# A change to a kernel

A Trainium2 kernel in raw Bass. Each change is traced through the code before it is run; then its result is given, and at the end why.

## The inputs

From the reference program:

~~~python
D_MODEL = 1024
BATCH = 1
SEQ = 256
DEPTH = 1
RET_HEADS = 8
RET_DK = 64
RET_DV = 128
RET_CHUNK = 128
ROPE_BASE = 10000.0
SB_HEADS = 8
SB_DH = 64
SB_BLOCK = 128
PEER_HEADS = 8
N_KEYS = 128
N_EXPERTS = N_KEYS * N_KEYS
PEER_TOPK = 16
PEER_DKEY = 256
PEER_CHUNK = 128
EPS = 1e-6
RET_QK = RET_HEADS * RET_DK
RET_V = RET_HEADS * RET_DV
SB_W = SB_HEADS * SB_DH
IN_SIZES = (RET_QK, RET_QK, RET_V, RET_V, SB_W, SB_W, SB_W, D_MODEL, D_MODEL)
IN_WIDTH = sum(IN_SIZES)
DEPTH_2 = 2
CHUNK = 64
N_MIXERS = 2
N_A_LAYERS = (DEPTH_2 + 1) // 2
N_B_LAYERS = DEPTH_2 // 2
SGU_CHUNK = 2 * CHUNK
SGU_HALF = D_MODEL
SGU_GROUPS = 16
SGU_GROUP_DIM = SGU_HALF // SGU_GROUPS
RWKV_HEAD_DIM = 64
RWKV_HEADS = D_MODEL // RWKV_HEAD_DIM
DECAY_LORA = 64
AAA_LORA = 64
GATE_LORA = 160
GN_EPS = 64e-5
N_SHIFT_MIX = 6
FFN_DIM = 2816
CONV_WIDTH = 3
RMS_EPS = 1e-6
_drawn_inputs = setup_inputs
def setup_inputs(seed=0):
    out = dict(first_inputs(seed))
    for name, value in second_inputs(seed + 1).items():
        if name != "x":
            out[name + "_2"] = value
    return out
def setup_inputs(seed=0):
    import zlib
    import numpy as np
    out = dict(_drawn_inputs(seed))
    spreads = {}
    factors = {'ret_k_norm': 2.995,
     'ret_group_norm': 2.78,
     'sb_q_norm': 3.978,
     'sb_k_norm': 4.257,
     'sgu_b_in_2': 3.666,
     'sgu_g_v_2': 5.213,
     'rwkv_w1_2': 8.0,
     'rwkv_w2_2': 8.0,
     'rwkv_a0_2': 3.331,
     'rwkv_a1_2': 8.0,
     'rwkv_a2_2': 8.0,
     'rwkv_k_k_2': 3.266,
     'rwkv_ln_w_2': 3.01,
     'rwkv_ln_b_2': 7.784,
     'ffn_conv_b_2': 3.216}
    for name, (base, spread) in spreads.items():
        noise = np.random.default_rng([zlib.crc32(name.encode()), seed]).standard_normal(out[name].shape)
        drawn = base * np.exp(spread * noise) if base else spread * noise
        out[name] = __import__('jax').numpy.asarray(drawn.astype(out[name].dtype))
    for name, factor in factors.items():
        out[name] = (out[name] * factor).astype(out[name].dtype)
    return out
~~~

## The kernel

This version passes the check below. Parts that the changes do not touch are left out, as marked.

~~~python
import numpy as np
import concourse.bass as bass
from concourse import mybir
P = 128
D = 1024
KT = D // P
SEQ = 256
TC = SEQ // P
HEADS = 8
DK = 64
DV = 128
N_KEYS = 128
# ... lines 13 to 30 left out
RQ, RK, RV, SQ, SK, SV, RG, GA, GB = 0, 512, 1024, 2048, 2560, 3072, 3584, 4608, 5632
PROJ_W = 6656
CONST_PARTS = [("ident", 128), ("ones", 128), ("iota", 128), ("decay", HEADS * 256), ("cos", 64), ("sin", 64), ("stick_neg", 128),
# ... lines 34 to 39 left out
CONST_W = _at
# ... lines 41 to 66 left out
ROWS_RING = 8
# ... lines 68 to 89 left out
def build(nc, d_x, d_const, d_param, d_rows, d_ring, d_k12, d_u, d_v, d_up, d_down, d_brow, d_final, d_out, upto=99):
    plan = BankPlan()
    sems = {}
    def S(name):
        if name not in sems:
            sems[name] = nc.alloc_semaphore(name)
        return sems[name]
    base = (nc.sbuf_base + 31) // 32 * 32
    total = (nc.sbuf_base + nc.sbuf_bytes_remaining - base) // 4
    def view(name, at, shape, dt=F32):
        return nc.alloc_sbuf_tensor_at(name, [P] + list(shape), dt, offset=base + 4 * at)
# ... lines 101 to 109 left out
    const = keep("const", [CONST_W])
    param = keep("param", [PARAM_W])
    K12_AT = at
# ... lines 113 to 123 left out
    RING_AT = at
    SLOT_W = 2 * UNIT_W
    raw_at = [RING_AT + UNIT_W * n for n in range(RAW_SLOTS)]
    unit_raw = [view(f"unit_raw{n}", w, [UNIT_W]) for n, w in enumerate(raw_at)]
    unit_lo = [view(f"unit_lo{n}", w, [UNIT_W], F32R) for n, w in enumerate(raw_at)]
# ... lines 129 to 135 left out
    def C(name):
        a, w = CONST_AT[name]
        return const[:, a:a + w]
# ... lines 139 to 141 left out
    ident = C("ident")
    decay = C("decay").rearrange("p (h i) -> p h i", h=HEADS)
    cos, sin = (C(n).rearrange("p (c f) -> p c f", c=TC) for n in ("cos", "sin"))
# ... lines 145 to 157 left out
    assert a + 2048 <= total
# ... lines 159 to 168 left out
    sc = view("sc", a, [TC, 16, N_KEYS])
# ... lines 170 to 178 left out
    best = view("best", a, [TC, HEADS, TOPK])
    a += 256
    pos = view("pos", a, [TC, SLOTS], U32)
    a += 256
    pos12 = view("pos12", a, [2, TC, SLOTS], U32)
    a += 512
    pos12f = view("pos12f", a, [2, TC, SLOTS])
    a += 512
    pick = view("pick", a, [3, TC, SLOTS])
    a += 768
    HALF_TILES = N_KEYS // 2
    HALF_ROUND = HALF_TILES // ROWS_RING
    EXP_ROUND, PICK_ROUND = 6, 7
    table = view("table", RING_AT, [N_KEYS, SEQ])
    U_AT = RING_AT + N_KEYS * SEQ
    assert RING_AT + HALF_TILES * SEQ == ARENA_AT and a <= U_AT
    rows_at = [U_AT + D * i for i in range(ROWS_RING - 1)] + [EXTRA_AT]
    assert U_AT + D * (ROWS_RING - 1) <= total
    rows_raw = [view(f"rows_raw{i}", w, [D]) for i, w in enumerate(rows_at)]
    rows_lo = [view(f"rows_lo{i}", w, [D], F32R) for i, w in enumerate(rows_at)]
    rows_hi = [view(f"rows_hi{i}", XN_AT + D * i, [D], F32R) for i in range(2)]
    rows_hi_f = [t[:, :].bitcast(F32) for t in rows_hi]
    x_lo = view("x_lo", DECAY_AT, [KT, SEQ], F32R)
    keys2_weightT = view("keys2_weightT", EXTRA_AT + D, [2, SEQ])
# ... lines 203 to 211 stand in the diff
    b_v = view("b_v", BROW_AT, [D])
    b_s = view("b_s", BROW_AT + 1024, [8, P])
    ln_w = view("ln_w", BROW_AT + 2048, [PAIRS, DK])
    ln_b = view("ln_b", BROW_AT + 2560, [PAIRS, DK])
    uT = view("uT", ARENA_AT, [KT, SEQ])
    vv = view("vv", ARENA_AT + 2048, [TC, D])
    yT = view("yT", ARENA_AT + 4096, [KT, SEQ])
    y_lo = view("y_lo", ARENA_AT + 4096, [KT, SEQ], F32R)
    y_hi = view("y_hi", ARENA_AT + 6144, [KT, SEQ], F32R)
    x_lo_sgu = view("x_lo_sgu", ARENA_AT + 10240, [KT, SEQ], F32R)
    sq_junk = view("sq_junk", ARENA_AT + 6144, [TC, D])
    ws = view("ws", ARENA_AT + 8192, [16, P])
    acc = view("acc", ARENA_AT, [2, 4, SEQ])
    gate = view("gate", ARENA_AT + 2048, [2, 2, SEQ])
    h_raw = [view(f"h_raw{i}", ARENA_AT + 3072 + 512 * i, [2, SEQ]) for i in range(2)]
    h_lo = [view(f"h_lo{i}", ARENA_AT + 3072 + 512 * i, [2, SEQ], F32R) for i in range(2)]
    h_hi = [view(f"h_hi{i}", ARENA_AT + 4096 + 512 * i, [2, SEQ], F32R) for i in range(2)]
    xf_lo = view("xf_lo", ARENA_AT + 6144, [KT, SEQ], F32R)
    HALF_UP = 2048
    first_slots = [[(SLOT_OF[UNIT_AT[n]] + 4) % RAW_SLOTS, SLOT_OF[UNIT_AT[n]]] for n in ("SOUT", "WO")]
    up_slots = [f + [n for n in range(4) if n not in f] for f in first_slots]
    assert first_slots == [[2, 3], [0, 1]]
    up_tensors = lambda name, dt: [[[view(f"{name}{l}{i}{v}", raw_at[up_slots[l][2 * i + v]], [KT, 256], dt) for v in range(2)] for i in range(2)] for l in range(2)]
    up_raw, up_lo = up_tensors("up_raw", F32), up_tensors("up_lo", F32R)
    up_hi = [[view(f"up_hi{i}{v}", ARENA_AT + 8192 + SLOT_W * i + HALF_UP * v, [KT, 256], F32R) for v in range(2)] for i in range(2)]
    down_at = [RING_AT + SLOT_W * (2 + i) for i in range(2)]
    down_raw = [view(f"down_raw{i}", w, [2, D]) for i, w in enumerate(down_at)]
    down_lo = [view(f"down_lo{i}", w, [2, D], F32R) for i, w in enumerate(down_at)]
    down_hi = [view(f"down_hi{i}", w + 2 * D, [2, D], F32R) for i, w in enumerate(down_at)]
# ... lines 241 to 249 left out
    rT, kT, sgT, aaT, gT = (unit(n, 3 + i) for i, n in enumerate(("rT", "kT", "sgT", "aaT", "gT")))
# ... lines 251 to 261 left out
    def twice(name, at_, i):
        return [view(f"{name}{n}", w, [PAIRS, P]) for n, w in enumerate((at_, spare_at[i]))]
# ... lines 264 to 267 left out
    m_xd, m_yd, m_ex, m_x2, m_y2, m_x4, m_y4 = (
        view(n, kslot[i], [PAIRS, P]) for i, n in enumerate(("m_xd", "m_yd", "m_ex", "m_x2", "m_y2", "m_x4", "m_y4")))
# ... lines 270 to 287 left out
    PS = [nc.alloc_psum_tensor(f"bank{b}", [P, 512], F32) for b in range(8)]
    filled = [S(f"bank{b}_filled") for b in range(8)]
    drained = [S(f"bank{b}_drained") for b in range(8)]
# ... lines 291 to 297 left out
    def wait_filled(eng, name):
        b, k = plan.at[name]
        eng.wait_ge(filled[b], k + 1)
        return PS[b]
# ... lines 302 to 315 left out
    def bc(ap, shape):
        return ap.to_broadcast([P] + list(shape))
    with nc.Block() as block:
        @block.tensor
        def _(pe):
            mm = nc.tensor.matmul
            def fill(name):
# ... lines 323 to 325 left out
                return PS[b]
# ... lines 327 to 423 left out
            def stick_sums(half):
                pe.wait_ge(S("softplus_ready"), half + 1)
                for h in range(4):
                    o = fill(("cum", 4 * half + h))
                    mm(o[:, 0:256], C("from_on"), SP[:, h, 0:256], start=True, stop=False)
                    mm(o[:, 128:256], C("ones"), SP[:, h, 256:384], start=False, stop=True)
                    full(("cum", 4 * half + h), mm(o[:, 256:384], C("from_on"), SP[:, h, 256:384], start=True, stop=True))
# ... lines 431 to 513 left out
                pe.wait_ge(drained[b], used)
            def hidden(t, q, first):
                o = PS[q % 4][:, 0:SEQ]
                if not (first and q < 4):
                    pe.wait_ge(S("hidden_used"), t - 3)
                pe.wait_ge(S("u_hi_ready"), t + 1)
                hi, lo = (w.rearrange("p (k e) -> p k e", k=KT) for w in (rows_hi[q % 2][:, :], rows_lo[q][:, :]))
                for k in range(KT):
                    mm(o, hi[:, k, :], x_hi[:, k, :], start=k == 0, stop=False)
                    mm(o, hi[:, k, :], x_lo[:, k, :], start=False, stop=False)
                pe.wait_ge(S("u_lo_ready"), t + 1)
                for k in range(KT):
                    m = mm(o, lo[:, k, :], x_hi[:, k, :], start=False, stop=k == KT - 1)
                m.then_inc(S("hidden_filled"), 1)
            def hidden_round(i, first=False):
                for q in range(ROWS_RING):
                    hidden(i * ROWS_RING + q, q, first)
            hidden_round(0, True)
            with pe.Fori(1, PICK_ROUND) as i:
                hidden_round(i)
            plan.next = 4
            for c in range(TC):
                pe.wait_ge(S("pick_ready"), c + 1)
                o = fill(("pk", c))
                for j in range(3):
                    t = nc.tensor.transpose(o[:, j * P:(j + 1) * P], pick[:, j, c, :], ident)
# ... lines 540 to 557 stand in the diff
            if upto < 4:
                return
            def output(t, q, first=False, last=False):
                banks = [(c, h, PS[4 + 2 * c + h][:, :]) for c in range(TC) for h in range(2)]
                rows_of = lambda w, h: w[:, h * 512:(h + 1) * 512]
                tokens = lambda w, c: w[:, c * P:(c + 1) * P]
                pe.wait_ge(S("a_hi_ready"), t + 1)
                for c, h, o in banks:
                    mm(o, tokens(a_hi[q % 2], c), rows_of(rows_hi[q % 2], h), start=first, stop=False, skip_group_check=True)
# ... lines 567 to 592 stand in the diff
            pe.wait_ge(S("experts_added"), 4)
            for j in range(2):
                rows("sv", UNIT_AT["SV"] + 2 * j, j, x_hi, x_lo_sgu, arrived=norm_arrived(2) if j == 0 else None)
            for b in range(4):
                cols("su", UNIT_AT["SU"] + b, b, x_hi, x_lo_sgu)
            release[UNIT_AT["WS"]] = (S("ws_ready"), 1)
            pe.wait_ge(S("vv_ready"), 2)
            pe.wait_ge(S("ws_ready"), 1)
            for b in range(4):
                o = fill(("sp", b))
                for m in range(2):
                    for par in range(2):
                        g = 2 * (2 * b + m) + par
                        for c in range(TC):
                            t = mm(o[DK * par:DK * par + DK, m * SEQ + c * P:m * SEQ + (c + 1) * P], vv[:, c, g * DK:(g + 1) * DK],
                                   ws[:, g, :], start=True, stop=True)
                full(("sp", b), t)
            def y_arrived(k):
                pe.wait_ge(S("y_hi_ready"), k // 2 + 1)
                pe.wait_ge(S("y_lo_ready"), k // 2 + 1)
            for j in range(2):
                rows("so", UNIT_AT["SOUT"] + 2 * j, j, y_hi, y_lo, arrived=None if j else y_arrived)
            if upto < 6:
                return
            def feed_forward(l):
# ... lines 618 to 621 left out
                def up(n, s, reuse):
                    if reuse is not None:
                        pe.wait_ge(S("up_used"), reuse)
                    for v in range(2):
                        pe.wait_ge(S(f"up_hi{v}_ready"), n + (base_ + 1))
                        for m in range(2):
                            o = PS[2 * s + v][:, m * SEQ:(m + 1) * SEQ]
# ... lines 629 to 638 left out
                def down(n, s, first=False, last=False):
                    pe.wait_ge(S("h_hi_ready"), n + (base_ + 1))
                    pe.wait_ge(S("down_hi_ready"), n + (base_ + 1))
                    for part, (h, w) in enumerate(((h_hi, down_hi), (h_lo, down_hi), (h_hi, down_lo))):
                        if part:
                            pe.wait_ge(S("h_lo_ready" if part == 1 else "down_lo_ready"), n + (base_ + 1))
                        for m in range(2):
                            for c in range(TC):
                                for b in range(2):
                                    t = mm(PS[4 + 2 * c + b][:, :], h[s][:, m, c * P:(c + 1) * P], w[s][:, m, b * 512:(b + 1) * 512],
                                           start=first and part == 0 and m == 0, stop=last and part == 2 and m == 1, skip_group_check=True)
# ... lines 650 to 652 left out
                down(0, 0, first=True)
                up(2, 0, base_ + 1)
                down(1, 1)
                with pe.Fori(1, FBLOCKS // 2) as i:
# ... lines 657 to 660 left out
                down(FBLOCKS - 1, 0, last=True)
# ... lines 662 to 673 left out
            for n, name in enumerate(("r", "k")):
# ... lines 675 to 677 left out
            for x, name in enumerate(("lw", "la")):
# ... lines 679 to 684 left out
            for x, (name, after) in enumerate((("w2", "lw"), ("a2", "la"))):
# ... lines 686 to 695 left out
            for b in range(4):
                o = fill(("kn", b))
                full(("kn", b), mm(o[:, :], C("head_ones"), ssT[:, 2 * b:2 * b + 2, :], start=True, stop=True))
# ... lines 699 to 766 left out
            def step_out(c):
                s = c % 2
                wait_drained(pe, ("u", c))
                if c < NRC - 1:
                    o = fill(("ds", c))
# ... lines 772 to 775 left out
                    full(("ds", c), t)
# ... lines 777 to 783 left out
            for c in range(NRC):
# ... lines 785 to 794 left out
                for p in range(PAIRS):
                    t = mm(o[:, p:p + 1], bd_n[:, p, :], C("ones")[:, 0:1], start=True, stop=True)
# ... lines 797 to 843 left out
        def _(sp):
# ... lines 845 to 856 left out
            sp.dma_start(k12[:, :, :], d_k12).then_inc(S("k12_loaded"), 16)
            last = {1: UNIT_AT["BRET"], 2: UNIT_AT["WQ"]}.get(upto, UNIT_AT["SV"])
            for n in range(3, last):
                load(n)
            if upto >= 3:
                for j in range(2):
                    for c in range(TC):
                        wait_filled(sp, ("wo", j, c))
                for q in range(ROWS_RING):
                    sp.dma_start(rows_raw[q][:, :], d_u[q]).then_inc(S(f"u{q}_loaded"), 16)
                with sp.Fori(1, N_KEYS // ROWS_RING) as i:
                    for q in range(ROWS_RING):
                        sp.wait_ge(S("hidden_filled"), i * ROWS_RING + (q + 1 - ROWS_RING))
                        sp.dma_start(rows_raw[q][:, :], d_u[i * ROWS_RING + q]).then_inc(S(f"u{q}_loaded"), 16)
            if upto >= 4:
                for q in range(ROWS_RING):
                    sp.wait_ge(S("hidden_filled"), N_KEYS - ROWS_RING + q + 1)
                    sp.dma_start(rows_raw[q][:, :], d_v[q]).then_inc(S(f"v{q}_loaded"), 16)
                def v_rounds(start, stop):
                    with sp.Fori(start, stop) as i:
                        for q in range(ROWS_RING):
                            sp.wait_ge(S("rows_used"), i * ROWS_RING + (q + 1 - ROWS_RING))
                            sp.dma_start(rows_raw[q][:, :], d_v[i * ROWS_RING + q]).then_inc(S(f"v{q}_loaded"), 16)
                rounds = [HALF_TILES // ROWS_RING + n for n in (2, 3, 4, 5, 6, 8)]
# ... lines 881 to 887 stand in the diff
                        load(UNIT_AT["SV"] + n, free=True)
                    v_rounds(rounds[n], rounds[n + 1])
            if upto >= 5:
                sp.wait_ge(S("rows_used"), N_KEYS)
                sp.dma_start(b_v[:, :], d_brow[:, 0:1024]).then_inc(S("b_v_loaded"), 16)
                sp.dma_start(b_s[:, :, :], d_brow[:, 2048:3072].rearrange("p (m t) -> p m t", m=8)).then_inc(S("b_s_loaded"), 16)
                sp.dma_start(ln_w[:, :, :], d_brow[:, 1024:1536].rearrange("p (m v) -> p m v", m=8)).then_inc(S("ln_loaded"), 16)
                sp.dma_start(ln_b[:, :, :], d_brow[:, 1536:2048].rearrange("p (m v) -> p m v", m=8)).then_inc(S("ln_loaded"), 16)
                for n in range(UNIT_AT["SV"] + RAW_SLOTS, UNIT_AT["R"]):
                    load(n)
            def feed_loads(l):
                base_ = FBLOCKS * l
                def up(n, s, free, half=None):
                    if free is not None:
                        sp.wait_ge(S("up_filled"), free)
                    for v in range(2) if half is None else (half,):
                        sp.dma_start(whole(up_raw[l][s][v]), d_up[l][n][:, v * HALF_UP:(v + 1) * HALF_UP].rearrange("p (k n) -> p k n", k=KT)).then_inc(S(f"up{s}{v}_loaded"), 16)
                def down(n, s, free):
                    if free is not None:
                        sp.wait_ge(S("down_done"), free)
                    sp.dma_start(whole(down_raw[s]), d_down[l][n].rearrange("p (m n) -> p m n", m=2)).then_inc(S(f"down{s}_loaded"), 16)
                before = UNIT_AT["WO" if l else "SOUT"]
                if l == 0:
                    wait_released(sp, UNIT_AT["WS"])
# ... lines 912 to 920 left out
                with sp.Fori(1, FBLOCKS // 2) as i:
# ... lines 922 to 962 left out
        def _(act):
# ... lines 964 to 988 left out
            def units_ahead(last):
                while made[0] <= last:
# ... lines 991 to 1007 left out
            for j in range(N_WIN):
# ... lines 1009 to 1031 left out
                if j in (8, 10):
                    act.wait_ge(S("minus_abs_ready"), (j - 6) // 2)
                    step(A(SP[:, :, :], SP[:, :, :], ACT.Exp))
                    A(SP[:, :, :], SP[:, :, :], ACT.Ln, bias=C("ones")[:, 0:1]).then_inc(S("ln_ready"), 1)
                if j in (9, 11):
                    act.wait_ge(S("stick_log_ready"), (j - 7) // 2)
                    A(W[:, :, :], Z[:, :, :], ACT.Exp).then_inc(S("stick_w_ready"), 1)
            if upto < 2:
                return
            hi_of(("sb", 1), sb_hi[:, 2:4, :])
            act.wait_ge(S("ret_ms"), 1)
            A(stat[:, 416:432], stat[:, 416:432], ACT.Sqrt).then_inc(S("ret_sd"), 1)
            for b in range(4):
                hi_of(("rt", b), ret_hi[:, 2 * b:2 * b + 2, :], ("ret_group_norm", 2 * b))
            units_ahead(UNIT_AT["WOUT"] + 2)
            for b in range(4):
                hi_of(("mt", b), mix_hi[:, 2 * b:2 * b + 2, :])
            units_ahead(UNIT_AT["WOUT"] + 3)
            if upto < 3:
                return
            norm_sums(1)
            units_ahead(UNIT_AT["WQ"] + 2)
            norm_split(1, "norm_ffn")
            for b in range(8):
                units_ahead(min(UNIT_AT["WQ"] + 3 + b, UNIT_AT["SV"] - 1))
                if b % 2:
                    copy(("pq", b), qT[:, 2 * b:2 * b + 2, :])
            for c in range(TC):
                for g in range(4):
                    copy(("ps", c, g), sc[:, c, 4 * g:4 * g + 4, :])
# ... lines 1062 to 1068 stand in the diff
                    if not early:
                        act.wait_ge(S("hidden_filled"), t - 1)
# ... lines 1071 to 1077 stand in the diff
            for c in range(TC):
                act.wait_ge(S("margin_ready"), c + 1)
                A(pick[:, 2, c, :], pick[:, 2, c, :], ACT.Exp).then_inc(S("margin_exp"), 1)
            with act.Fori(EXP_ROUND, HALF_TILES // ROWS_RING) as i:
                hidden_round(i)
            for c in range(TC):
                o = wait_filled(act, ("pk", c))
# ... lines 1085 to 1094 stand in the diff
                for q in range(ROWS_RING):
                    t = i * ROWS_RING + q
                    act.wait_ge(S(f"v{q}_loaded"), i * 16 + 16)
# ... lines 1098 to 1110 stand in the diff
            norm_sums(2)
            units_ahead(UNIT_AT["SV"] + 1)
            norm_split(2, "norm_mix0")
            units_ahead(UNIT_AT["SV"] + 2)
            for j in range(2):
                units_ahead(UNIT_AT["SV"] + 4 + 2 * j)
                for c in range(TC):
                    wait_drained(act, ("sv", j, c))
                    step.mark(A(vv[:, c, j * 512:(j + 1) * 512], vv[:, c, j * 512:(j + 1) * 512], ACT.Gelu))
            step.sync()
            for c in range(TC):
                A(sq_junk[:, c, :], vv[:, c, :], ACT.Square, accum_out=stat[:, 432 + c:433 + c]).then_inc(S("vv_ss"), 1)
            act.wait_ge(S("vv_ms"), 1)
            A(stat[:, 434:436], stat[:, 434:436], ACT.Sqrt).then_inc(S("vv_sd"), 1)
            units_ahead(UNIT_AT["SU"] + 3)
            for b in range(4):
                o = wait_filled(act, ("su", b))
                for m in range(2):
                    t = A(uT[:, 2 * b + m, :], o[:, m * SEQ:(m + 1) * SEQ], ACT.Gelu, bias=col("b_u", 2 * b + m))
                drain(("su", b), t)
            units_ahead(UNIT_AT["SOUT"] + 2)
            for b in range(4):
                act.wait_ge(S("yT_ready"), 2 * b + 2)
                A(y_hi[:, 2 * b:2 * b + 2, :], yT[:, 2 * b:2 * b + 2, :], ACT.Copy).then_inc(S("y_hi_ready"), 1)
# ... lines 1135 to 1137 left out
            def feed_forward(l):
# ... lines 1139 to 1148 left out
                def block_(n, s, first):
                    act.wait_ge(S("up_filled"), n + (base_ + 1))
                    if not first:
                        act.wait_ge(S("h_raw_ready"), n + (base_ - 1))
                    for j in range(4):
                        z = PS[2 * s + j // 2][:, (j % 2) * SEQ:(j % 2 + 1) * SEQ]
                        tap = lambda k: param[:, bass.ds(n * 16 + (at_ + 4 * j + k), 1)]
# ... lines 1156 to 1172 left out
                with act.Fori(1, FBLOCKS // 2 - 1) as i:
# ... lines 1174 to 1278 left out
        def _(ve):
# ... lines 1280 to 1299 left out
            def lo_of(name, dst, hi, gain=None):
                o = wait_filled(ve, name)
                ve.wait_ge(S("turned_hi"), hi_made[name])
                for m in range(2):
                    src = o[:, m * SEQ:(m + 1) * SEQ]
                    hi_m = hi[:, m, :].bitcast(F32)
                    if gain is None:
                        t = V.tensor_tensor(dst[:, m, :], src, hi_m, ALU.subtract)
                    else:
                        t = V.scalar_tensor_tensor(dst[:, m, :], src, col(gain[0], gain[1] + m), hi_m, ALU.mult, ALU.subtract)
# ... lines 1310 to 1331 left out
            def head_norm(s):
# ... lines 1333 to 1343 left out
                step(V.tensor_tensor(x, x, bc(rs.rearrange("p (c h) -> p c h", c=TC).unsqueeze(3), [TC, HEADS, DK]), ALU.mult))
                scaled = V.tensor_tensor(x, x, bc(qk_gain[:, s, :].unsqueeze(1).unsqueeze(1), [TC, HEADS, DK]), ALU.mult)
# ... lines 1346 to 1352 left out
                wave = lambda t: bc(t.unsqueeze(2), [TC, HEADS, half])
# ... lines 1354 to 1356 left out
                step.mark(V.tensor_tensor(x1, part[0], part[1], ALU.subtract))
# ... lines 1358 to 1372 left out
            def stick_logits(half):
                if half:
                    ve.wait_ge(S("stick_w_ready"), half)
                for h in range(4):
                    o = wait_filled(ve, ("zs", 4 * half + h))
                    diag = lambda t: t.rearrange("p (a n) -> p a n", n=P)[:, 0:3:2, :]
                    step.mark(V.scalar_tensor_tensor(diag(Z[:, h, :]), diag(o[:, 0:384]), DK ** -0.5,
                                                     bc(C("stick_neg").unsqueeze(1), [2, P]), ALU.mult, ALU.add))
# ... lines 1381 to 1386 left out
            def stick_weights(half):
                for h in range(4):
                    o = wait_filled(ve, ("cum", 4 * half + h))
                    drain(("cum", 4 * half + h), V.tensor_tensor(Z[:, h, :], Z[:, h, :], o[:, 0:384], ALU.subtract))
                wait_drained(ve, ("cum", 4 * half + 3))
                V.tensor_copy(stat[:, 480:481], C("ones")[:, 0:1]).then_inc(S("stick_log_ready"), 1)
# ... lines 1393 to 1411 left out
            wide = lambda a: bc(per(a).unsqueeze(3), [TC, HEADS, DV])
            step(V.tensor_reduce(per(384), yh, AX, ALU.add))
            step(V.tensor_scalar(stat[:, 384:400], stat[:, 384:400], 1.0 / DV, None, ALU.mult))
            step(V.tensor_tensor(yh, yh, wide(384), ALU.subtract))
# ... lines 1416 to 1470 left out
            for c in range(TC):
# ... lines 1472 to 1478 left out
                step(V.tensor_tensor(cand[:, c, :, :, :], bc(v4[:, :, 0, :].unsqueeze(3), [HEADS, TOPK, TOPK]),
                                     bc(v4[:, :, 1, :].unsqueeze(2), [HEADS, TOPK, TOPK]), ALU.add))
                flat = lambda h: cand[:, c, h, :, :].rearrange("p a b -> p (a b)")
                top16(HEADS, flat, lambda h: best[:, c, h, :], lambda h: pos[:, c, h * TOPK:(h + 1) * TOPK])
                step.mark(V.tensor_scalar(pos12[:, 0, c, :], pos[:, c, :], 4, None, ALU.logical_shift_right))
                step(V.tensor_scalar(pos12[:, 1, c, :], pos[:, c, :], TOPK - 1, None, ALU.bitwise_and))
                g4 = pick[:, 2, c, :].rearrange("p (h k) -> p h k", h=HEADS)
                V.tensor_tensor(g4, best[:, c, :, :], bc(best[:, c, :, 0:1], [HEADS, TOPK]), ALU.subtract).then_inc(S("margin_ready"), 1)
                step(V.tensor_copy(pos12f[:, :, c, :], pos12[:, :, c, :]))
                i4 = top_if[:, c, :, :].rearrange("p (h j) k -> p h j k", j=2)
                wait_filled(ve, ("ps", TC - 1, 3))
                for j in range(2):
                    step.mark(V.tensor_tensor(oh[:, j, :, :], bc(pos12f[:, j, c, :].unsqueeze(2), [SLOTS, TOPK]),
                                              bc(C("iota")[:, 0:TOPK].unsqueeze(1), [SLOTS, TOPK]), ALU.is_equal))
                step.sync()
                for j in range(2):
                    o4 = oh[:, j, :, :].rearrange("p (h k) a -> p h k a", h=HEADS)
                    step.mark(V.tensor_tensor(o4, o4, bc(i4[:, :, j, :].unsqueeze(2), [HEADS, TOPK, TOPK]), ALU.mult))
                step.sync()
                for j in range(2):
                    step.mark(V.tensor_reduce(pick[:, j, c, :], oh[:, j, :, :], AX, ALU.add))
                step.sync()
            for c in range(TC):
                g4 = pick[:, 2, c, :].rearrange("p (h k) -> p h k", h=HEADS)
                ve.wait_ge(S("margin_exp"), c + 1)
                step(V.tensor_reduce(stat[:, 448:456], g4, AX, ALU.add))
                step(V.reciprocal(stat[:, 464:472], stat[:, 448:456]))
# ... lines 1506 to 1553 stand in the diff
                    for h in range(2):
                        x = X[:, c, h * 512:(h + 1) * 512]
                        V.tensor_tensor(x, PS[4 + 2 * c + h][:, :], x, ALU.add).then_inc(S(sem), 1)
            add_open_banks("experts_added", "rows_used", N_KEYS)
            if upto < 5:
                return
            norm_rows(2)
            norm_split(2, "norm_mix0", x_lo_sgu)
            ve.wait_ge(S("b_v_loaded"), 16)
            ve.wait_ge(S("b_s_loaded"), 16)
            for j in range(2):
                for c in range(TC):
                    o = wait_filled(ve, ("sv", j, c))
                    drain(("sv", j, c), V.tensor_tensor(vv[:, c, j * 512:(j + 1) * 512], o[:, :], b_v[:, j * 512:(j + 1) * 512], ALU.add))
            wait_loaded(ve, UNIT_AT["WS"])
            ve.wait_ge(S("masks_loaded"), 16)
            V.tensor_tensor(ws[:, :, :], unit_raw[SLOT_OF[UNIT_AT["WS"]]][:, :].rearrange("p (g t) -> p g t", g=16), bc(C("up_to").unsqueeze(1), [16, P]), ALU.mult).then_inc(S("ws_ready"), 1)
            ve.wait_ge(S("vv_ss"), 2)
            V.tensor_scalar(stat[:, 434:436], stat[:, 432:434], 1.0 / D, EPS, ALU.mult, ALU.add).then_inc(S("vv_ms"), 1)
            ve.wait_ge(S("vv_sd"), 1)
            step(V.reciprocal(stat[:, 436:438], stat[:, 434:436]))
            for c in range(TC):
                V.tensor_scalar(vv[:, c, :], vv[:, c, :], stat[:, 436 + c:437 + c], None, ALU.mult).then_inc(S("vv_ready"), 1)
            for b in range(4):
                wait_drained(ve, ("su", b))
            for b in range(4):
                o = wait_filled(ve, ("sp", b))
                for m in range(2):
                    n = 2 * b + m
                    t = V.scalar_tensor_tensor(yT[:, n, :].rearrange("p (c t) -> p c t", c=TC), o[:, m * SEQ:(m + 1) * SEQ].rearrange("p (c t) -> p c t", c=TC),
                                               col("g_v", n), bc(b_s[:, n, :].unsqueeze(1), [TC, P]), ALU.mult, ALU.add)
# ... lines 1585 to 1589 left out
            for b in range(4):
                two = slice(2 * b, 2 * b + 2)
                ve.wait_ge(S("y_hi_ready"), b + 1)
                V.tensor_tensor(y_lo[:, two, :], yT[:, two, :], y_hi[:, two, :].bitcast(F32), ALU.subtract).then_inc(S("y_lo_ready"), 1)
# ... lines 1594 to 1596 left out
            def feed_forward(l):
                base_ = FBLOCKS * l
                at_ = PARAM_AT[f"conv{l}"]
                def lo_up(n, s):
                    ve.wait_ge(S("up_hi0_ready"), n + (base_ + 1))
                    V.tensor_tensor(whole(up_lo[l][s][0]), whole(up_raw[l][s][0]), as_f32(up_hi[s][0]), ALU.subtract).then_inc(S("up_lo0_ready"), 1)
                def block_(n, s, first):
                    ve.wait_ge(S("tap2_ready"), n * 4 + 4 * (base_ + 1))
                    z = [PS[2 * s + j // 2][:, (j % 2) * SEQ:(j % 2 + 1) * SEQ] for j in range(4)]
                    tap = lambda j, k: param[:, bass.ds(n * 16 + (at_ + 4 * j + k), 1)]
# ... lines 1607 to 1616 left out
                    if not first:
# ... lines 1618 to 1620 left out
                    V.tensor_tensor(whole(h_lo[s]), whole(h_raw[s]), as_f32(h_hi[s]), ALU.subtract).then_inc(S("h_lo_ready"), 1)
# ... lines 1622 to 1629 left out
                with ve.Fori(1, FBLOCKS // 2 - 1) as i:
# ... lines 1631 to 1646 left out
            step.mark(V.tensor_tensor(XX[:, :, 1:SEQ], XT[:, :, 0:SEQ - 1], XT[:, :, 1:SEQ], ALU.subtract))
# ... lines 1648 to 1650 left out
            for n, (mu, after, split) in enumerate(((0, None, True), (2, None, True), (1, ("r", 3), False), (4, ("k", 3), False), (3, ("lw",), True), (5, ("la",), False))):
                if after:
                    wait_filled(ve, after)
                for k in range(KT + 1):
                    if k < KT:
                        V.scalar_tensor_tensor(MX[n % 2][:, k, :], XX[:, k, :], col("mu", 8 * mu + k), XT[:, k, :], ALU.mult, ALU.add).then_inc(S("mix_ready"), 1)
                    if k and split:
                        ve.wait_ge(S("mx_hi_ready"), KT * splits + k)
                        V.tensor_tensor(mx_lo[n % 2][:, k - 1, :], MX[n % 2][:, k - 1, :], mx_hi[n % 2][:, k - 1, :].bitcast(F32), ALU.subtract).then_inc(S("mx_lo_ready"), 1)
# ... lines 1660 to 1666 left out
            V.tensor_tensor(sgT[:, :, :], clT[:, :, :], sgT[:, :, :], ALU.subtract).then_inc(S("cl_before_ready"), 1)
# ... lines 1668 to 1686 left out
            V.tensor_copy(stat[:, 481:482], C("ones")[:, 0:1]).then_inc(S("bd_free"), 1)
            for n, (dst, src) in enumerate(bd_sources(0)):
# ... lines 1689 to 1697 left out
            def step_state(c):
                wait_filled(ve, ("y_", c))
                o = wait_filled(ve, ("ds", c))
                drain(("ds", c), V.tensor_tensor(st8[:, :, :], eight(o), st8[:, :, :], ALU.add))
                wait_drained(ve, ("ds", c))
                V.tensor_tensor(st8[:, :, :], st8[:, :, :], bc(dec_end[:, :, c:c + 1], [PAIRS, DK]), ALU.mult).then_inc(S("state_ready"), 1)
# ... lines 1704 to 1711 left out
            for c in range(NRC):
                inv = m_r[c % 2]
                def masked(b, name, *dst):
                    o = wait_filled(ve, (name, c, b))
                    for n, (d, mask) in enumerate(dst):
                        t = V.tensor_tensor(d[:, 4 * b:4 * b + 4, :], quad(o), bc(C(mask).unsqueeze(1), [4, P]), ALU.mult)
# ... lines 1718 to 1735 left out
                for b in range(2):
                    h = slice(4 * b, 4 * b + 4)
                    V.tensor_tensor(inv[:, h, :], m_xd[:, h, :], bc(ident.unsqueeze(1), [4, P]), ALU.add).then_inc(S("r1_ready"), 1)
# ... lines 1739 to 1774 left out
            step(V.tensor_tensor(ys[:, c, :, :], ys[:, c, :, :], bc(each(64, c).unsqueeze(2), [PAIRS, DK]), ALU.subtract))
# ... lines 1776 to 1783 left out
            for h in range(2):
                m = slice(h * PAIRS // 2, (h + 1) * PAIRS // 2)
                step(V.tensor_tensor(ys[:, :, m, :], ys[:, :, m, :], bc(scale[:, :, m].unsqueeze(3), [NRC, PAIRS // 2, DK]), ALU.mult))
# ... lines 1787 to 1789 left out
            def yg_lo_of(p):
                ve.wait_ge(S("yg_hi_ready"), p + 1)
                V.tensor_tensor(yg_lo[:, p, :], ygT[:, p, :], yg_hi[:, p, :].bitcast(F32), ALU.subtract).then_inc(S("yg_lo_ready"), 1)
# ... lines 1793 to 1810 left out
        def _(g):
            lo_made = [0]
            def units_lo(end):
                while lo_made[0] < end:
# ... lines 1815 to 1820 left out
                    nc.gpsimd.tensor_tensor(unit_lo[SLOT_OF[n]][:, :], unit_raw[SLOT_OF[n]][:, :], unit_hi[h % HI_SLOTS][:, :].bitcast(F32), ALU.subtract).then_inc(S("unit_lo_ready"), 1)
# ... lines 1822 to 1824 left out
            with g.Fori(0, N_KEYS // ROWS_RING) as i:
                for q in range(ROWS_RING):
                    g.wait_ge(S("u_hi_ready"), i * ROWS_RING + (q + 1))
                    nc.gpsimd.tensor_tensor(rows_lo[q][:, :], rows_raw[q][:, :], rows_hi_f[q % 2], ALU.subtract).then_inc(S("u_lo_ready"), 1)
            if upto < 4:
                return
            with g.Fori(0, N_KEYS // ROWS_RING) as i:
                for q in range(ROWS_RING):
                    t = i * ROWS_RING + q
                    g.wait_ge(S("a_hi_ready"), i * ROWS_RING + (q + 1))
                    nc.gpsimd.tensor_tensor(a_lo[q % 2][:, :], table[:, t, :], a_hi_f[q % 2], ALU.subtract).then_inc(S("a_lo_ready"), 1)
# ... lines 1836 to 1840 left out
            def feed_forward(l):
                base_ = FBLOCKS * l
                def lo_up(n, s):
                    g.wait_ge(S("up_hi1_ready"), n + (base_ + 1))
                    nc.gpsimd.tensor_tensor(whole(up_lo[l][s][1]), whole(up_raw[l][s][1]), as_f32(up_hi[s][1]), ALU.subtract).then_inc(S("up_lo1_ready"), 1)
                def lo_down(n, s):
                    g.wait_ge(S("down_hi_ready"), n + (base_ + 1))
                    nc.gpsimd.tensor_tensor(whole(down_lo[s]), whole(down_raw[s]), as_f32(down_hi[s]), ALU.subtract).then_inc(S("down_lo_ready"), 1)
# ... lines 1849 to 1853 left out
                with g.Fori(1, FBLOCKS // 2) as i:
# ... lines 1855 to 1870 left out
            for n, t in enumerate(BD):
# ... lines 1872 to 1883 left out
            def rows_centred(c):
# ... lines 1885 to 1887 left out
                step(TT(y, y, bc(mean.unsqueeze(2), [PAIRS, DK]), ALU.subtract))
# ... lines 1889 to 1891 left out
            def rows_shift(c):
                wait_filled(g, ("y_", c))
                wait_drained(g, ("bo", c))
                step(TT(vst[:, c, :, :], vst[:, c, :, :], bc(bonus[:, c, :].unsqueeze(2), [PAIRS, DK]), ALU.mult))
# ... lines 1896 to 1924 left out
def _constants():
    out = np.zeros((P, CONST_W), np.float32)
# ... lines 1927 to 1951 left out
    put("iota", np.broadcast_to(q, (P, P)))
    return out
def _layout(inputs):
# ... lines 1955 to 1978 left out
    assert ring.shape == (N_UNITS, P, UNIT_W)
# ... lines 1980 to 1988 left out
    assert params.shape == (P, PARAM_W)
    rows = np.stack([f[n][0] for n in ("ret_q_norm", "ret_k_norm", "sb_q_norm", "sb_k_norm")])
    k12 = np.stack([f["peer_sub_keys_1"][0].T, f["peer_sub_keys_2"][0].T], axis=1)
    u = f["peer_u"][0].reshape(N_KEYS, N_KEYS, KT, P).transpose(0, 3, 2, 1).reshape(N_KEYS, P, D)
    v = f["peer_v"][0].reshape(N_KEYS, N_KEYS, D)
# ... lines 1994 to 2018 left out
~~~

## The check

Each version is built for the chip and then run in the instruction-level simulator with its race detector on. The run must end, and the outputs must be finite and agree with the reference within bounds. A version can fail by a data race, a semaphore race, a deadlock, NaN or inf, wrong values, a read of memory that it has not written, or a refusal by the build. The simulator fills memory that was never written with NaN and refuses most reads of bytes that still belong to an earlier tile.

## Change 1, to the kernel above

~~~diff
--- before.py
+++ after.py
@@ -203,9 +203,11 @@
     pickT = [view("keys1T", QK_GAIN_AT, [SEQ]), keys2_weightT[:, 0, :], keys2_weightT[:, 1, :]]
     ROWS_AT = CONST_AT["cos"][0]
     MASKS_AT = CONST_AT["up_to"][0]
-    onehot2 = view("onehot2", ROWS_AT, [2, 4, N_KEYS])
-    onehot1 = [view(f"onehot1{i}", w, [4, HALF_TILES]) for i, w in enumerate((ROWS_AT + 1024, K12_AT))]
-    assert ROWS_AT + 1024 + 256 <= CONST_W
+    onehot1 = view("onehot1", ROWS_AT, [4, N_KEYS])
+    onehot2 = view("onehot2", ROWS_AT + 4 * N_KEYS, [4, N_KEYS])
+    assert ROWS_AT + 2 * 4 * N_KEYS <= CONST_W
+    GROUPS = SEQ // 4
+    assert GROUPS == HALF_TILES
     a_hi = [view(f"a_hi{i}", XT_AT + SEQ * i, [SEQ], F32R) for i in range(2)]
     a_hi_f = [t[:, :].bitcast(F32) for t in a_hi]
     a_lo = [view(f"a_lo{i}", XT_AT + 512 + SEQ * i, [SEQ], F32R) for i in range(2)]
@@ -540,18 +542,17 @@
                 full(("pk", c), t)
             with pe.Fori(PICK_ROUND, HALF_ROUND) as i:
                 hidden_round(i)
-            def gate_group(group, q, bank):
+            def gate_group(group, q):
                 pe.wait_ge(S("onehots_ready"), group + 1)
-                s = q % 2
                 for j in range(4):
-                    t = mm(PS[bank + s][:, j * HALF_TILES:(j + 1) * HALF_TILES], onehot2[:, s, j, :], onehot1[s][:, j, :], start=True, stop=True)
+                    t = mm(PS[6 + q % 2][:, j * N_KEYS:(j + 1) * N_KEYS], onehot2[:, j, :], onehot1[:, j, :], start=True, stop=True)
                 t.then_inc(S("gates_filled"), 1)
             for q in range(ROWS_RING):
-                gate_group(q, q, 6)
+                gate_group(q, q)
                 hidden(HALF_TILES + q, q, False)
             with pe.Fori(HALF_ROUND + 1, N_KEYS // ROWS_RING) as i:
                 for q in range(ROWS_RING):
-                    gate_group(i * ROWS_RING + (q - HALF_TILES), q, 6)
+                    gate_group(i * ROWS_RING + (q - HALF_TILES), q)
                     hidden(i * ROWS_RING + q, q, False)
             for c in range(TC):
                 wait_drained(pe, ("pk", c))
@@ -567,26 +568,19 @@
                 pe.wait_ge(S("a_lo_ready"), t + 1)
                 for c, h, o in banks:
                     mm(o, tokens(a_lo[q % 2], c), rows_of(rows_hi[q % 2], h), start=False, stop=False, skip_group_check=True)
-                return banks, rows_of, tokens
-            def output_round(i, gates=True, first=False, last=False):
+                pe.wait_ge(S("v_lo_ready"), t + 1)
+                for c, h, o in banks:
+                    m = mm(o, tokens(a_hi[q % 2], c), rows_of(rows_lo[q], h), start=False, stop=last, skip_group_check=True)
+                m.then_inc(S("rows_used"), 1)
+            pe.wait_ge(S("hidden_used"), N_KEYS)
+            pe.wait_ge(S("gates_applied"), GROUPS)
+            for q in range(ROWS_RING):
+                output(q, q, first=q == 0)
+            with pe.Fori(1, N_KEYS // ROWS_RING - 1) as i:
                 for q in range(ROWS_RING):
-                    t = i * ROWS_RING + q
-                    if gates:
-                        gate_group(i * ROWS_RING + (q + HALF_TILES), q, 0)
-                    if first and q == 0:
-                        pe.wait_ge(S("gates_applied"), HALF_TILES)
-                    banks, rows_of, tokens = output(t, q, first=first and q == 0)
-                    pe.wait_ge(S("v_lo_ready"), t + 1)
-                    for c, h, o in banks:
-                        m = mm(o, tokens(a_hi[q % 2], c), rows_of(rows_lo[q], h), start=False, stop=last and q == ROWS_RING - 1, skip_group_check=True)
-                    m.then_inc(S("rows_used"), 1)
-            pe.wait_ge(S("hidden_used"), N_KEYS)
-            output_round(0, first=True)
-            with pe.Fori(1, HALF_ROUND) as i:
-                output_round(i)
-            with pe.Fori(HALF_ROUND, N_KEYS // ROWS_RING - 1) as i:
-                output_round(i, gates=False)
-            output_round(N_KEYS // ROWS_RING - 1, gates=False, last=True)
+                    output(i * ROWS_RING + q, q)
+            for q in range(ROWS_RING):
+                output(N_KEYS - ROWS_RING + q, q, last=q == ROWS_RING - 1)
             if upto < 5:
                 return
             transposes_of_norm(2)
@@ -881,7 +875,7 @@
                 v_rounds(1, rounds[0])
                 for n in range(RAW_SLOTS):
                     if upto >= 5 and n == 0:
-                        sp.wait_ge(S("gates_applied"), 2 * HALF_TILES)
+                        sp.wait_ge(S("gates_applied"), GROUPS)
                         sp.dma_start(const[:, MASKS_AT:], d_const[:, MASKS_AT:]).then_inc(S("masks_loaded"), 16)
                     if upto >= 5:
                         sp.wait_ge(S("rows_used"), HALF_TILES)
@@ -1062,7 +1056,10 @@
             def hidden_gelu(t, q):
                 act.wait_ge(S("hidden_filled"), t + 1)
                 A(table[:, t, :], PS[q % 4][:, 0:SEQ], ACT.Gelu_apprx_tanh).then_inc(S("hidden_used"), 1)
-            def hidden_round(i, first=False):
+            def hidden_gelu_in_bank(t, q):
+                act.wait_ge(S("hidden_filled"), t + 1)
+                A(PS[q % 4][:, 0:SEQ], PS[q % 4][:, 0:SEQ], ACT.Gelu_apprx_tanh).then_inc(S("gelu_ready"), 1)
+            def hidden_round(i, first=False, in_bank=0):
                 for q in range(ROWS_RING):
                     t = i * ROWS_RING + q
                     early = first and q < 2
@@ -1071,7 +1068,7 @@
                     act.wait_ge(S(f"u{q}_loaded"), i * 16 + 16)
                     A(rows_hi[q % 2][:, :], rows_raw[q][:, :], ACT.Copy).then_inc(S("u_hi_ready"), 1)
                     if not early:
-                        hidden_gelu(t - 2, (q - 2) % ROWS_RING)
+                        (hidden_gelu_in_bank if q >= ROWS_RING - in_bank else hidden_gelu)(t - 2, (q - 2) % ROWS_RING)
             hidden_round(0, True)
             with act.Fori(1, EXP_ROUND) as i:
                 hidden_round(i)
@@ -1085,10 +1082,11 @@
                 for j in range(3):
                     t = A(pickT[j][:, c * P:(c + 1) * P], o[:, j * P:(j + 1) * P], ACT.Copy)
                 drain(("pk", c), t)
-            with act.Fori(HALF_TILES // ROWS_RING, N_KEYS // ROWS_RING) as i:
-                hidden_round(i)
+            hidden_round(HALF_ROUND, in_bank=2)
+            with act.Fori(HALF_ROUND + 1, N_KEYS // ROWS_RING) as i:
+                hidden_round(i, in_bank=ROWS_RING)
             for t in (N_KEYS - 2, N_KEYS - 1):
-                hidden_gelu(t, t % ROWS_RING)
+                hidden_gelu_in_bank(t, t % ROWS_RING)
             if upto < 4:
                 return
             def output_round(i, first=False):
@@ -1098,13 +1096,12 @@
                     if not (first and q < 2):
                         act.wait_ge(S("rows_used"), t - 1)
                     A(rows_hi[q % 2][:, :], rows_raw[q][:, :], ACT.Copy).then_inc(S("v_hi_ready"), 1)
+                    if first and q == 0:
+                        act.wait_ge(S("gates_applied"), GROUPS)
+                        act.wait_ge(S("hidden_used"), N_KEYS)
                     A(a_hi[q % 2][:, :], table[:, t, :], ACT.Copy).then_inc(S("a_hi_ready"), 1)
-            act.wait_ge(S("gates_applied"), HALF_TILES)
             output_round(0, True)
-            with act.Fori(1, HALF_ROUND) as i:
-                output_round(i)
-            act.wait_ge(S("gates_applied"), 2 * HALF_TILES)
-            with act.Fori(HALF_ROUND, N_KEYS // ROWS_RING) as i:
+            with act.Fori(1, N_KEYS // ROWS_RING) as i:
                 output_round(i)
             if upto < 5:
                 return
@@ -1506,48 +1503,42 @@
                 V.tensor_tensor(g4, g4, bc(stat[:, 464:472].unsqueeze(2), [HEADS, TOPK]), ALU.mult).then_inc(S("pick_ready"), 1)
             for c in range(TC):
                 wait_drained(ve, ("pk", c))
-            def one_hots(n, s, half):
-                V.tensor_tensor(onehot1[s][:, :, :], bc(C("iota")[:, half * HALF_TILES:(half + 1) * HALF_TILES].unsqueeze(1), [4, HALF_TILES]),
-                                bc(pickT[0][:, bass.ds(n * 4, 4)].unsqueeze(2), [4, HALF_TILES]), ALU.is_equal)
+            V.memset(table[:, HALF_TILES:, :], 1.0)
+            def one_hots(n):
+                V.tensor_tensor(onehot1[:, :, :], bc(C("iota").unsqueeze(1), [4, N_KEYS]),
+                                bc(pickT[0][:, bass.ds(n * 4, 4)].unsqueeze(2), [4, N_KEYS]), ALU.is_equal)
                 of = lambda j, q: pickT[j][:, bass.ds(n * 4 + q, 1)]
                 for q in range(4):
-                    t = V.tensor_scalar(onehot2[:, s, q, :], C("iota"), of(1, q), of(2, q), ALU.is_equal, ALU.mult)
+                    t = V.tensor_scalar(onehot2[:, q, :], C("iota"), of(1, q), of(2, q), ALU.is_equal, ALU.mult)
                 t.then_inc(S("onehots_ready"), 1)
-            def apply_gates(n, s, half):
-                ve.wait_ge(S("gates_filled"), n + (half * HALF_TILES + 1))
-                h = table[:, half * HALF_TILES:(half + 1) * HALF_TILES, bass.ds(n * 4, 4)]
-                g_ = PS[(6, 0)[half] + s][:, 0:4 * HALF_TILES].rearrange("p (q n) -> p n q", q=4)
-                V.tensor_tensor(h, g_, h, ALU.mult).then_inc(S("gates_applied"), 1)
-            GROUPS = SEQ // 4
-            assert GROUPS == HALF_TILES
-            for s in range(2):
-                one_hots(s, s, 0)
+            def hidden_into_table(t, q):
+                ve.wait_ge(S("gelu_ready"), t - (HALF_TILES - 1))
+                h = table[:, t, :]
+                V.tensor_tensor(h, PS[q % 4][:, 0:SEQ], h, ALU.mult).then_inc(S("hidden_used"), 1)
+            def gates_into_table(n, q, first=False, last=False):
+                ve.wait_ge(S("gates_filled"), n + 1)
+                if not last:
+                    one_hots(n + 1)
+                h = table[:, :, bass.ds(n * 4, 4)]
+                V.tensor_tensor(h, PS[6 + q % 2][:, :].rearrange("p (q n) -> p n q", q=4), h, ALU.mult).then_inc(S("gates_applied"), 1)
+                if not first:
+                    hidden_into_table(n + (HALF_TILES - 1), (q - 1) % ROWS_RING)
+            one_hots(0)
             ve.wait_ge(S("hidden_used"), HALF_TILES)
-            with ve.Fori(0, GROUPS // 2 - 1) as i:
-                for s in range(2):
-                    apply_gates(i * 2 + s, s, 0)
-                    one_hots(i * 2 + (s + 2), s, 0)
-            for s in range(2):
-                apply_gates(GROUPS - 2 + s, s, 0)
-                one_hots(s, s, 1)
+            for q in range(ROWS_RING):
+                gates_into_table(q, q, first=q == 0)
+            with ve.Fori(1, GROUPS // ROWS_RING - 1) as i:
+                for q in range(ROWS_RING):
+                    gates_into_table(i * ROWS_RING + q, q)
+            for q in range(ROWS_RING):
+                gates_into_table(GROUPS - ROWS_RING + q, q, last=q == ROWS_RING - 1)
+            hidden_into_table(N_KEYS - 1, ROWS_RING - 1)
             if upto < 4:
                 return
-            def rows_lo_of(i, q):
-                ve.wait_ge(S("v_hi_ready"), i * ROWS_RING + (q + 1))
-                V.tensor_tensor(rows_lo[q][:, :], rows_raw[q][:, :], rows_hi_f[q % 2], ALU.subtract).then_inc(S("v_lo_ready"), 1)
-            def output_round(i, last=False):
+            with ve.Fori(0, N_KEYS // ROWS_RING) as i:
                 for q in range(ROWS_RING):
-                    rows_lo_of(i, q)
-                    apply_gates(i * ROWS_RING + q, q % 2, 1)
-                    if not (last and q >= ROWS_RING - 2):
-                        one_hots(i * ROWS_RING + (q + 2), q % 2, 1)
-            ve.wait_ge(S("hidden_used"), N_KEYS)
-            with ve.Fori(0, HALF_ROUND - 1) as i:
-                output_round(i)
-            output_round(HALF_ROUND - 1, last=True)
-            with ve.Fori(HALF_ROUND, N_KEYS // ROWS_RING) as i:
-                for q in range(ROWS_RING):
-                    rows_lo_of(i, q)
+                    ve.wait_ge(S("v_hi_ready"), i * ROWS_RING + (q + 1))
+                    V.tensor_tensor(rows_lo[q][:, :], rows_raw[q][:, :], rows_hi_f[q % 2], ALU.subtract).then_inc(S("v_lo_ready"), 1)
             def add_open_banks(sem, ready, count):
                 ve.wait_ge(S(ready), count)
                 for c in range(TC):
~~~

### Trace

1. Hunks in order.
- Views: `onehot1` and `onehot2` become single [4, 128] buffers at `ROWS_AT` and `ROWS_AT + 512`; `GROUPS` = 64 moves up.
- PE gates: `gate_group(group, q)` writes four 128-column products into PS[6 + q % 2]; the second gate pass (banks 0 and 1) goes.
- PE output: it waits `hidden_used` 128 and `gates_applied` 64, then runs 128 tiles.
- SP: the mask load waits `gates_applied` 64.
- ACT: `hidden_gelu_in_bank` is new and increments `gelu_ready`; `hidden_round` gains `in_bank`; round 8 uses 2, rounds 9 to 15 use 8, and the last two tiles are in bank.
- ACT output: waits move inside the round.
- DVE: memset of table rows 64..127 to 1.0, one-hots for 128 keys, `hidden_into_table`, `gates_into_table`, and a plain `rows_lo` loop.

2. One-hot space. 2 * 4 * 128 = 1024 words from `ROWS_AT`, where the old pair of buffers ended at 1280. The new assert bounds it. `iota` is listed before `cos`, so it is not covered. `up_to` may be covered, but the mask reload waits `gates_applied` 64, after every one-hot has been consumed. This closes.

3. Does a single one-hot buffer race with PE? `one_hots(n + 1)` follows `wait_ge(S("gates_filled"), n + 1)`, attached to the last matmul of group n. PE reads the next one after `wait_ge(S("onehots_ready"), group + 1)`. Matmuls complete in program order, so the wait covers all four.

4. Banks 6 and 7. Each gate product is 128 columns, four fill 512 floats, one bank. Group 2 refills bank 6 after `onehots_ready` 3. `one_hots(2)` is issued by DVE in `gates_into_table(1)`, behind the multiply of group 0, and DVE is a strict FIFO. Bank 6 has therefore been read. The DVE multiply has one PSUM input and one SBUF input, which is legal.

5. Memset. The old contents of table rows 64..127 are arena views such as `pick`. PE reads `pick` for the transposes, ACT drains them, and DVE waits drained ("pk", c) before the memset. Who writes those rows next? PE reaches hidden(64) only after gate_group(0), which needs `onehots_ready` 1, issued after the memset. The memset is ordered before any tile 64 result.

6. ACT by hand, round 8, t = 64 + q, tile handled t - 2. The line is `(hidden_gelu_in_bank if q >= ROWS_RING - in_bank else hidden_gelu)(t - 2, ...)`. With in_bank = 2 the threshold is q >= 6.
- q = 0, 1: tiles 62, 63 go to the table, as intended.
- q = 2, 3, 4, 5: tiles 64, 65, 66, 67 also use `hidden_gelu`, writing table[:, 64..67, :] and incrementing `hidden_used`.
- q = 6, 7: tiles 68, 69 are the first in bank.
The DVE side expects tile 64 in bank: `ve.wait_ge(S("gelu_ready"), t - (HALF_TILES - 1))` asks for 1 at t = 64.

7. Is ACT's write of row 64 ordered with DVE's multiplies? `gates_into_table(0)` reads and writes `table[:, :, bass.ds(n * 4, 4)]`, all 128 rows, columns 0..3, row 64 included. DVE's waits before it are `hidden_used` 64 and `gates_filled` 1. ACT's gelu of tile 64 waits only `hidden_filled` 65. PE issues hidden(64) after gate_group(0), and that depends on one_hots(0), not on the multiply. Nothing from multiply 0 reaches ACT, and nothing from gelu 64 reaches multiply 0. The accesses overlap at row 64, columns 0..3, unordered.

8. Multiply 1 repeats it. DVE waits `gates_filled` 2, which PE gives after hidden(64) was issued, but PE waited on no ACT increment for tile 64 there: hidden(65) needs `hidden_used` 62. Multiply 1 reads row 64, columns 4..7, without having seen ACT's write. Row 65 is likewise open.

9. Does the run get further? After multiply 1, DVE calls `hidden_into_table(64, 0)` and waits `gelu_ready` 1. That increment comes from tile 68. `onehots_ready` stands at 3 by then. PE does groups 0, 1, 2 and hidden 64, 65, 66, then gate_group(3) waits `onehots_ready` 4. `one_hots(3)` sits behind DVE's blocked wait. ACT waits `hidden_filled` 68 for tile 67. PE, DVE and ACT wait on each other for ever. This stop is certain, but both sides of the conflict in steps 7 and 8 execute before it.

10. Semaphore check on `hidden_used`: ACT alone has incremented it before the stop, since DVE never reaches its first increment. The mixed counting is not met.

11. The output part: ACT reads the table after `gates_applied` 64 and `hidden_used` 128, and the last `hidden_into_table(127)` comes after the last gate multiply, so both waits are needed and present. PE overwrites banks 4 to 7 only after `gates_applied` 64, with the same cover. `rows_lo` waits `v_hi_ready`. None of this is reached.

12. Weighing. The threshold q >= 6 sends tiles 64..67 straight into table rows that DVE is already multiplying. The unordered pair (ACT gelu 64 against DVE multiply 0 or 1) is present on every schedule and is executed first. The three-way wait at gate group 3 follows a little later and is equally certain, so a hang is the nearest alternative if the detector judges only accesses that overlap in time. The forecast is a data race on table row 64.

Verdict before the run: it fails with a data race (chance of passing: 2 in 100).

### Result

The version failed with a data race.

~~~text
RaceCondition: Single-core race (core 0)
WRITE(table_95) without proper synchronization with prior op WRITE(table_95) which is DVE instruction #451, but this WRITE is only synchronized with DVE instructions through #445.
Prior Instruction I-10942 : DVE TensorTensor out=[dt.float32@table_95_set:[[32768, 128], [256, 128], [1, 4]]] in=[dt.float32@bank6_set:[[512, 128], [1, 128], [128, 4]], dt.float32@table_95_set:[[32768, 128], [256, 128], [1, 4]]] op=AluOpType.mult  update:S[gates_applied]++1
Current Instruction I-9033 : ACT Activation wait:S[hidden_filled]>=65 out=[dt.float32@table_95_set+16384:[[32768, 128], [1, 256]]] in=[dt.float32@bank0_set:[[512, 128], [1, 256]], 0, 1, 0] func=ActivationFunctionType.Gelu_apprx_tanh  update:S[hidden_used]++1
~~~

## Trying a fix

Steps 6 and 7 found it: ACT I-9033, tile 64, writes table row 64 unordered with DVE #451, multiply 0. Tiles 64 to 67 need `in_bank=6`. Unmentioned: DVE's row and column multiplies overlap each other without a completion wait; that is mended too.

~~~diff
--- before.py
+++ after.py
@@ -1083,5 +1083,5 @@
                     t = A(pickT[j][:, c * P:(c + 1) * P], o[:, j * P:(j + 1) * P], ACT.Copy)
                 drain(("pk", c), t)
-            hidden_round(HALF_ROUND, in_bank=2)
+            hidden_round(HALF_ROUND, in_bank=ROWS_RING - 2)
             with act.Fori(HALF_ROUND + 1, N_KEYS // ROWS_RING) as i:
                 hidden_round(i, in_bank=ROWS_RING)
@@ -1520,7 +1520,9 @@
                 if not last:
                     one_hots(n + 1)
+                ve.wait_ge(S("hidden_used"), n + (HALF_TILES - 1))
                 h = table[:, :, bass.ds(n * 4, 4)]
                 V.tensor_tensor(h, PS[6 + q % 2][:, :].rearrange("p (q n) -> p n q", q=4), h, ALU.mult).then_inc(S("gates_applied"), 1)
                 if not first:
+                    ve.wait_ge(S("gates_applied"), n + 1)
                     hidden_into_table(n + (HALF_TILES - 1), (q - 1) % ROWS_RING)
             one_hots(0)
~~~

Threshold q >= 2 keeps tiles 62 and 63 in the table and sends 64 to 127 through `gelu_ready`, 64 counts in all. The added waits ask for counts that earlier DVE instructions give: `hidden_used` n + 63 for tile n + 62, and `gates_applied` n + 1 for multiply n. Neither can close a cycle. The new risk is a hidden ordering fault in the output part, behind left-out lines, which seems small. Chance of passing: 85 in 100.

The patched version passed the check.

The run confirms that with `in_bank=ROWS_RING - 2` the version passes, and the patch cures the reported fault; it was not run on a chip. The two DVE waits were not run alone, so neither is proven to be what the check needs. The forecast's "counts that earlier DVE instructions give" is false for groups 0 and 1: ACT gives the `hidden_used` counts 63 and 64.

## Why change 1 failed

The deciding rule is that two engines' overlapping accesses, at least one of them a write, need a semaphore path between them; it comes from the message and from the Trainium skill's overview page, where engines run in parallel and meet only through semaphores. Before the change, ACT wrote rows 64 to 127 while DVE multiplied only rows 0 to 63, and DVE waited for `hidden_used` 128 before it multiplied the upper half.

A chip would be harmed: a late gelu can overwrite gated values. By the code the waits also close into a hang (not run).

The trace in hindsight. The forecast of the failure was right. Step 6 decided it with the threshold q >= 6, and step 7 found the exact pair. The message settles which multiply is reported: group 0, not group 1. Step 11's "both waits are needed" is false for ACT: the 128th `hidden_used` count comes from DVE's multiply of row 127, which follows the last gate multiply on DVE's queue, so that wait covers both. The stop in step 9 recounts correctly but was not run; in the patched version tile 64 raises `gelu_ready`, so that cycle is gone.

The trace never asked whether DVE's table multiplies need an order among themselves. In `gates_into_table`, multiply n writes columns of row n + 63 and `hidden_into_table` reads that row next, with no wait on the multiply. The Trainium skill's Vector engine page says that queue order does not make such a read safe. The patched version waits for `gates_applied` n + 1 there, and for `hidden_used` n + 63 before multiply n. Whether the checker would have objected without them was not run.

To carry over. When a pipelined loop handles a tile behind its index, here t - 2, and a change switches its destination partway, work out by hand which q handles the first switched tile, then check that no tile on the wrong side is written into a buffer that another engine updates with no wait ordering the two. Where one engine then updates the same buffer along rows and along columns, look for a completion wait between the two.
